# Rescheduling of the attention score matmuls and their PSUM placement in the mixer pair loop

A Trainium2 kernel in raw Bass, reviewed for correctness before it was run.

## The reference

~~~python
import math
import jax, jax.numpy as jnp
from jax import lax
import numpy as np
D_MODEL = 1024
BATCH = 1
SEQ = 512
DEPTH = 2
DEC_BATCH = 1
DEC_SEQ = 32
PAST_LEN = 256
CHUNK = 64
Q_BLOCK = 128
N_HEADS = 8
HEAD_DIM = 64
V_DIM = 2 * HEAD_DIM
ATTN_QK = N_HEADS * HEAD_DIM
ATTN_V = N_HEADS * V_DIM
D_LRU = D_MODEL
LRU_BLOCKS = 16
LRU_BW = D_LRU // LRU_BLOCKS
CONV_W = 4
LRU_C = 8.0
D_FF = 4 * D_MODEL
EPS = 1e-6
NEG = -1e30
IN_SIZES = (ATTN_QK, ATTN_QK, ATTN_QK, ATTN_QK, ATTN_V, D_LRU, D_LRU, D_MODEL, D_MODEL)
D_IN = 4 * ATTN_QK + ATTN_V + 2 * D_LRU + 2 * D_MODEL
kernel_name = "hybrid_diffattn_rglru_streaming_step"
def _rms(x, g):
    x32 = x.astype(jnp.float32)
    y = x32 * lax.rsqrt(jnp.mean(x32 * x32, axis=-1, keepdims=True) + EPS) * g.astype(jnp.float32)
    return y.astype(x.dtype)
def _alibi_slopes():
    i = jnp.arange(1, N_HEADS + 1, dtype=jnp.float32)
    return jnp.exp2(-8.0 * i / N_HEADS)
def _diff_attn(q1, q2, k1, k2, v, q_pos, k_pos, lam):
    scale = HEAD_DIM ** -0.5
    dist = jnp.abs(q_pos[:, None] - k_pos[None, :]).astype(jnp.float32)
    bias = -_alibi_slopes()[:, None, None] * dist[None]
    allowed = (k_pos[None, :] // CHUNK) <= (q_pos[:, None] // CHUNK)
    bias = jnp.where(allowed[None], bias, NEG)
    s1 = jnp.einsum('bqhd,bkhd->bhqk', q1, k1).astype(jnp.float32) * scale + bias
    s2 = jnp.einsum('bqhd,bkhd->bhqk', q2, k2).astype(jnp.float32) * scale + bias
    p = jax.nn.softmax(s1, axis=-1) - lam * jax.nn.softmax(s2, axis=-1)
    return jnp.einsum('bhqk,bkhd->bqhd', p.astype(v.dtype), v)
def _prompt_attn(q1, q2, k1, k2, v, lam):
    B, S = q1.shape[:2]
    nb = S // Q_BLOCK
    pos = jnp.arange(S, dtype=jnp.int32)
    def to_blocks(t):
        return jnp.swapaxes(t.reshape(B, nb, Q_BLOCK, N_HEADS, HEAD_DIM), 0, 1)
    def blk(args):
        a1, a2, qp = args
        return _diff_attn(a1, a2, k1, k2, v, qp, pos, lam)
    out = lax.map(blk, (to_blocks(q1), to_blocks(q2), pos.reshape(nb, Q_BLOCK)))
    return jnp.swapaxes(out, 0, 1).reshape(B, S, N_HEADS, V_DIM)
def _causal_conv(x, buf, w, b):
    T = x.shape[1]
    xp = jnp.concatenate([buf.astype(x.dtype), x], axis=1)
    y = sum(xp[:, j:j + T] * w[j] for j in range(CONV_W)) + b
    return y, xp[:, -(CONV_W - 1):]
def _rg_lru(x, w_r, b_r, w_i, b_i, lam_param, h0):
    B, T, _ = x.shape
    xb = x.reshape(B, T, LRU_BLOCKS, LRU_BW)
    r_gate = jax.nn.sigmoid((jnp.einsum('btnc,ncd->btnd', xb, w_r).reshape(B, T, D_LRU) + b_r).astype(jnp.float32))
    i_gate = jax.nn.sigmoid((jnp.einsum('btnc,ncd->btnd', xb, w_i).reshape(B, T, D_LRU) + b_i).astype(jnp.float32))
    log_a = -LRU_C * r_gate * jax.nn.softplus(-lam_param.astype(jnp.float32))
    a = jnp.exp(log_a)
    u = jnp.sqrt(-jnp.expm1(2.0 * log_a)) * (i_gate * x.astype(jnp.float32))
    u = u.at[:, 0].add(a[:, 0] * h0.astype(jnp.float32))
    def comb(left, right):
        a1, b1 = left
        a2, b2 = right
        return a1 * a2, a2 * b1 + b2
    _, h = lax.associative_scan(comb, (a, u), axis=1)
    return h.astype(x.dtype), h[:, -1]
def _layer(x, l, p, k_past, v_past, conv_buf, h0):
    B, T, _ = x.shape
    lam_init = 0.8 - 0.6 * math.exp(-0.3 * l)
    h = _rms(x, p['g_mix_pre'])
    proj = h @ p['w_in']
    idx = np.cumsum(IN_SIZES)[:-1].tolist()
    q1, q2, k1, k2, v, ux, ug, ga, gb = jnp.split(proj, idx, axis=-1)
    q1 = q1.reshape(B, T, N_HEADS, HEAD_DIM)
    q2 = q2.reshape(B, T, N_HEADS, HEAD_DIM)
    k1 = k1.reshape(B, T, N_HEADS, HEAD_DIM)
    k2 = k2.reshape(B, T, N_HEADS, HEAD_DIM)
    v = v.reshape(B, T, N_HEADS, V_DIM)
    lq1 = p['lambda_q1'].astype(jnp.float32); lk1 = p['lambda_k1'].astype(jnp.float32)
    lq2 = p['lambda_q2'].astype(jnp.float32); lk2 = p['lambda_k2'].astype(jnp.float32)
    lam = jnp.exp(jnp.sum(lq1 * lk1)) - jnp.exp(jnp.sum(lq2 * lk2)) + lam_init
    k_rows = jnp.concatenate([k1, k2], axis=2)
    if k_past is None:
        o = _prompt_attn(q1, q2, k1, k2, v, lam)
    else:
        P = k_past.shape[1]
        K = jnp.concatenate([k_past.astype(x.dtype), k_rows], axis=1)
        V = jnp.concatenate([v_past.astype(x.dtype), v], axis=1)
        q_pos = P + jnp.arange(T, dtype=jnp.int32)
        k_pos = jnp.arange(P + T, dtype=jnp.int32)
        o = _diff_attn(q1, q2, K[:, :, :N_HEADS], K[:, :, N_HEADS:], V, q_pos, k_pos, lam)
    o = _rms(o, p['g_sub']) * (1.0 - lam_init)
    branch_a = o.reshape(B, T, ATTN_V) @ p['w_branch_attn']
    uc, conv_new = _causal_conv(ux, conv_buf, p['conv_w'], p['conv_b'])
    hl, h_last = _rg_lru(uc, p['w_rg'], p['b_rg'], p['w_ig'], p['b_ig'], p['lru_lambda'], h0)
    branch_b = (hl * jax.nn.gelu(ug)) @ p['w_branch_lru']
    m = jax.nn.sigmoid(ga) * branch_a + jax.nn.sigmoid(gb) * branch_b
    x = x + _rms(m @ p['w_out'], p['g_mix_post'])
    f = jnp.square(jax.nn.relu(_rms(x, p['g_mlp_pre']) @ p['w_up'])) @ p['w_down']
    x = x + _rms(f, p['g_mlp_post'])
    return x, k_rows, v, conv_new, h_last
def setup_inputs(seed: int = 0) -> dict:
    key = jax.random.key(seed)
    ks = jax.random.split(key, 32)
    f32 = jnp.float32
    nrm = lambda k, s, sc: jax.random.normal(k, s, f32) * sc
    gain = lambda k, s: 1.0 + 0.05 * jax.random.normal(k, s, f32)
    u = jax.random.uniform(ks[20], (DEPTH, D_LRU), f32, 0.9, 0.999)
    a_base = u ** (1.0 / LRU_C)
    lru_lambda = jnp.log(a_base) - jnp.log1p(-a_base)
    return {
        'x_prompt': nrm(ks[0], (BATCH, SEQ, D_MODEL), 1.0),
        'x_sample': nrm(ks[1], (DEC_BATCH, DEC_SEQ, D_MODEL), 1.0),
        'cache_k': nrm(ks[2], (DEPTH, DEC_BATCH, PAST_LEN, 2 * N_HEADS, HEAD_DIM), 1.0),
        'cache_v': nrm(ks[3], (DEPTH, DEC_BATCH, PAST_LEN, N_HEADS, V_DIM), 1.0),
        'state_conv': nrm(ks[4], (DEPTH, DEC_BATCH, CONV_W - 1, D_LRU), 1.0),
        'state_lru': nrm(ks[5], (DEPTH, DEC_BATCH, D_LRU), 0.5),
        'w_in': nrm(ks[6], (DEPTH, D_MODEL, D_IN), D_MODEL ** -0.5),
        'lambda_q1': nrm(ks[7], (DEPTH, HEAD_DIM), 0.1),
        'lambda_k1': nrm(ks[8], (DEPTH, HEAD_DIM), 0.1),
        'lambda_q2': nrm(ks[9], (DEPTH, HEAD_DIM), 0.1),
        'lambda_k2': nrm(ks[10], (DEPTH, HEAD_DIM), 0.1),
        'g_sub': gain(ks[11], (DEPTH, V_DIM)),
        'conv_w': nrm(ks[12], (DEPTH, CONV_W, D_LRU), CONV_W ** -0.5),
        'conv_b': nrm(ks[13], (DEPTH, D_LRU), 0.01),
        'w_rg': nrm(ks[14], (DEPTH, LRU_BLOCKS, LRU_BW, LRU_BW), LRU_BW ** -0.5),
        'b_rg': nrm(ks[15], (DEPTH, D_LRU), 0.01),
        'w_ig': nrm(ks[16], (DEPTH, LRU_BLOCKS, LRU_BW, LRU_BW), LRU_BW ** -0.5),
        'b_ig': nrm(ks[17], (DEPTH, D_LRU), 0.01),
        'lru_lambda': lru_lambda,
        'w_branch_attn': nrm(ks[18], (DEPTH, ATTN_V, D_MODEL), ATTN_V ** -0.5),
        'w_branch_lru': nrm(ks[19], (DEPTH, D_LRU, D_MODEL), D_LRU ** -0.5),
        'w_out': nrm(ks[21], (DEPTH, D_MODEL, D_MODEL), D_MODEL ** -0.5),
        'w_up': nrm(ks[22], (DEPTH, D_MODEL, D_FF), D_MODEL ** -0.5),
        'w_down': nrm(ks[23], (DEPTH, D_FF, D_MODEL), D_FF ** -0.5),
        'g_mix_pre': gain(ks[24], (DEPTH, D_MODEL)),
        'g_mix_post': gain(ks[25], (DEPTH, D_MODEL)),
        'g_mlp_pre': gain(ks[26], (DEPTH, D_MODEL)),
        'g_mlp_post': gain(ks[27], (DEPTH, D_MODEL)),
    }
def reference(x_prompt, x_sample, cache_k, cache_v, state_conv, state_lru,
              w_in, lambda_q1, lambda_k1, lambda_q2, lambda_k2, g_sub,
              conv_w, conv_b, w_rg, b_rg, w_ig, b_ig, lru_lambda,
              w_branch_attn, w_branch_lru, w_out, w_up, w_down,
              g_mix_pre, g_mix_post, g_mlp_pre, g_mlp_post):
    xp, xs = x_prompt, x_sample
    pk, pv, pc, pl = [], [], [], []
    sk, sv, sc, sl = [], [], [], []
    for l in range(DEPTH):
        p = dict(w_in=w_in[l], lambda_q1=lambda_q1[l], lambda_k1=lambda_k1[l],
                 lambda_q2=lambda_q2[l], lambda_k2=lambda_k2[l], g_sub=g_sub[l],
                 conv_w=conv_w[l], conv_b=conv_b[l], w_rg=w_rg[l], b_rg=b_rg[l],
                 w_ig=w_ig[l], b_ig=b_ig[l], lru_lambda=lru_lambda[l],
                 w_branch_attn=w_branch_attn[l], w_branch_lru=w_branch_lru[l],
                 w_out=w_out[l], w_up=w_up[l], w_down=w_down[l],
                 g_mix_pre=g_mix_pre[l], g_mix_post=g_mix_post[l],
                 g_mlp_pre=g_mlp_pre[l], g_mlp_post=g_mlp_post[l])
        Bp = xp.shape[0]
        zero_buf = jnp.zeros((Bp, CONV_W - 1, D_LRU), xp.dtype)
        zero_h = jnp.zeros((Bp, D_LRU), jnp.float32)
        xp, k_r, v_r, c_n, h_n = _layer(xp, l, p, None, None, zero_buf, zero_h)
        pk.append(k_r); pv.append(v_r); pc.append(c_n); pl.append(h_n)
        xs, k_r, v_r, c_n, h_n = _layer(xs, l, p, cache_k[l], cache_v[l], state_conv[l], state_lru[l])
        sk.append(k_r); sv.append(v_r); sc.append(c_n); sl.append(h_n)
    return (xp, xs,
            jnp.stack(pk), jnp.stack(pv), jnp.stack(pc), jnp.stack(pl),
            jnp.stack(sk), jnp.stack(sv), jnp.stack(sc), jnp.stack(sl))
_drawn_inputs = setup_inputs
def setup_inputs(seed=0):
    import zlib
    import numpy as np
    out = dict(_drawn_inputs(seed))
    spreads = {}
    factors = {'lambda_q2': 3.328, 'b_rg': 29.665, 'b_ig': 8.0}
    for name, (base, spread) in spreads.items():
        noise = np.random.default_rng([zlib.crc32(name.encode()), seed]).standard_normal(out[name].shape)
        drawn = base * np.exp(spread * noise) if base else spread * noise
        out[name] = __import__('jax').numpy.asarray(drawn.astype(out[name].dtype))
    for name, factor in factors.items():
        out[name] = (out[name] * factor).astype(out[name].dtype)
    return out
~~~

## The kernel before

This version passed the check below.

Parts that the change does not touch are left out, as marked.

~~~python
import math
from contextlib import ExitStack
import concourse.bass as bass
from concourse import mybir
P = 128
ALU = mybir.AluOpType
ACT = mybir.ActivationFunctionType
F32 = mybir.dt.float32
F32R = mybir.dt.float32r
EPS = 1e-6
NHEAD = 8
HD = 64
VD = 128
CHUNK = 64
SCALE = HD ** -0.5
KT = 8
NS = 32
NP_ = 512
NT = NS + NP_
HT = NT // 2
PAST = 256
NKS = PAST + NS
CW = 4
LW = 548
LH = LW // 2
PR = 35
WR = 4
TL = 144
T_GB, T_WA, T_WL, T_WO, T_MLP = 48, 56, 64, 72, 80
(R_GPRE, R_GPOST, R_MPRE, R_MPOST, R_CW, R_CB, R_BR, R_BI, R_LAM, R_SC, R_SL) = (0, 1, 2, 3, 4, 8, 9, 10, 11, 12, 15)
NEG_DIST = 2.6e32
HW = (288, 256)
HC = (slice(0, 288), slice(288, 544))
CHUNKS = ((0,), (1,), (2, 3), (4, 5), (6, 7))
Q_ORDER = (3, 4, 1, 2, 0)
UNITS = ((0, (0,)), (0, (1,)), (1, (0,)), (1, (1,)), (2, (0, 1)), (3, (0, 1)), (4, (0, 1)))
TURN_AT = {3: 0, 4: 1, 6: 2, 7: 3, 8: 4, 10: 5, 11: 6}
WEIGH_AT = {7: 0, 8: 1, 11: 2, 12: 3}
TURNED_BY = (3, 4, 6, 7)
NU, NW = 7, 4
def need(eng, sem, value, first=False):
    if first or isinstance(value, int) and value <= 0:
        return
    eng.wait_ge(sem, value)
class TileNo:
    def __init__(self, value, slot, hi=None, held=None, deep=False, apart=0):
        self.value, self.slot, self.deep, self.apart = value, slot, deep, apart
        self.hi = (slot if deep else slot % 2) if hi is None else hi
        self.held = (0 if deep else value - 1) if held is None else held
    def __add__(self, k):
        return TileNo(self.value + k, (self.slot + k) % WR if self.slot < WR else k % WR, deep=self.deep, apart=self.apart)
    def landed(self):
        if self.slot == WR:
            return 16 * (self.apart + 1)
        return 4 * (self.value - self.slot) + (16 - 16 * self.apart if self.slot == 0 else 16)
def hybrid_encoder(nc, A, out):
    DEPTH = A["w_in"].shape[0]
    with ExitStack() as ctx:
        base = (nc.sbuf_base + 31) // 32 * 32
        arena = {}
        def at(name, shape, dt, offset):
            size = 4
            for s in shape[1:]:
                size *= s
            assert offset + size <= nc.sbuf_usable_end, (name, offset + size)
            arena[name] = (offset, size)
            return nc.alloc_sbuf_tensor_at(name, shape, dt, offset=offset)
        top = [base]
        def room(nbytes):
            o = top[0]
            top[0] += (nbytes + 31) // 32 * 32
            assert top[0] <= nc.sbuf_usable_end, top[0] - nc.sbuf_usable_end
            return o
        def sb(name, shape, dt=F32):
            size = 4
            for s in shape[1:]:
                size *= s
            return at(name, shape, dt, room(size))
        def sem(name):
            return ctx.enter_context(nc.semaphore(name))
        TILE = NT * 4
        X = sb("X", [P, KT, NT])
        W_RAW_AT = room(WR * KT * P * 4)
        w_raw = at("w_raw", [P, WR, KT, P], F32, W_RAW_AT)
        w_lo = at("w_lo", [P, WR, KT, P], F32R, W_RAW_AT)
        W_HI_AT = room(2 * KT * P * 4)
        S_AT = room(14592)
# ... lines 88 to 110 left out
        T = sb("T", [P, 2, NT])
        H_AT = room(2 * KT * TILE)
# ... lines 113 to 116 left out
        BIG = room(4 * KT * TILE)
        O = at("O", [P, KT, NT], F32, BIG)
        o_lo = at("o_lo", [P, KT, NT], F32R, BIG)
        h_sample = at("h_sample", [P, KT, 2, NS], F32R, BIG + 7 * TILE)
        L = at("L", [P, KT, NT], F32, BIG + KT * TILE)
        l_lo = at("l_lo", [P, KT, NT], F32R, BIG + KT * TILE)
        GA = at("GA", [P, KT, NT], F32, BIG + 2 * KT * TILE)
# ... lines 124 to 126 left out
        GB = at("GB", [P, KT, NT], F32, BIG + 3 * KT * TILE)
        u_hi = at("u_hi", [P, KT, NT], F32R, BIG)
        u_lo = at("u_lo", [P, KT, NT], F32R, BIG + KT * TILE)
        MIX_AT, QUARTER = BIG + 2 * KT * TILE, 4 * HT * 4
# ... lines 131 to 138 left out
        V_AT = room(5 * 256 * 4 * 2 + 8192)
# ... lines 140 to 146 left out
        Y = at("Y", [P, KT, NT], F32, V_AT)
# ... lines 148 to 153 left out
        R_AT = room(7 * 552 * 4)
        U = at("U", [P, 2, 552], F32, R_AT)
# ... lines 156 to 182 left out
        PJ = ctx.enter_context(nc.psum_tensor("PJ", [P, 2, 2, 512], F32))
        PX = ctx.enter_context(nc.psum_tensor("PX", [P, 4, 512], F32))
# ... lines 185 to 206 left out
        past_landed, past_turned, pk_hi_ready, pk_lo_ready, pv_hi_ready, pv_lo_ready = map(
            sem, ("past_landed", "past_turned", "pk_hi_ready", "pk_lo_ready", "pv_hi_ready", "pv_lo_ready"))
        bias_ready, scores_done, biased, max_ready, exp_done, norm_step, p_ready = map(
            sem, ("bias_ready", "scores_done", "biased", "max_ready", "exp_done", "norm_step", "p_ready"))
        p_turned, pt_hi_ready, pt_lo_ready, pv_done, o_placed = map(
            sem, ("p_turned", "pt_hi_ready", "pt_lo_ready", "pv_done", "o_placed"))
        o_squared, o_ssq, o_rs, o_normed, o_hi_ready, o_lo_ready = map(
            sem, ("o_squared", "o_ssq", "o_rs", "o_normed", "o_hi_ready", "o_lo_ready"))
        wg_zero, wg_landed, hist_ready, conv_first, conv_step, gates_done, lru_act, lru_step = map(
            sem, ("wg_zero", "wg_landed", "hist_ready", "conv_first", "conv_step", "gates_done", "lru_act", "lru_step"))
# ... lines 217 to 253 left out
        def out_tile(l, i):
            return TileNo(TL * l + T_WO + i, i % WR, deep=True, apart=2 * l + 1)
        def mlp_tile(l, j):
            n = TL * l + T_MLP + j
            if j == 0:
                return TileNo(n, WR, WR, 0, deep=True, apart=2 * l + 1)
            return TileNo(n, j % WR, deep=True, apart=2 * l + 2)
        def up_tile(l, i):
            return mlp_tile(l, i if i < 4 else 8 * (i // 4) - 4 + i % 4 + 2 * (i % 4 > 1))
        def down_tile(l, c, d):
            if c < 6:
                return mlp_tile(l, 8 * c + 6 + d + 2 * (d > 1))
            return mlp_tile(l, ((54, 55, 58, 62), (59, 60, 61, 63))[c - 6][d])
        def pair_no(l, c, q):
            return 12 * l + 2 * (c - 2) + q
        def down_no(l, c, d):
            return 30 * l + (4 * c + d if c < 7 else 27 + d)
        w_quarters = w_raw[:].rearrange("p s (g k) n -> p (s g) (k n)", g=2)
        def trio_bank(j, h):
            return PJ[:, j, h, 0:HW[h]] if j < 2 else PX[:, 2 + h, 0:HW[h]]
        def x_count(S):
            return 10 * (S - 1)
        def x_whole(S):
            return 10 * S
        def squares(l, s):
            return 20 * l + 10 * s
        def sums(l, s):
            return 18 * l + 9 * s
        def halves(t):
            return t.rearrange("p (a b) -> p a b", a=2)
        def cols(g):
            return slice(0, P) if g == 0 else slice(NS + P * (g - 1), NS + P * g)
        def q_shape(qi):
            qs = Q_ORDER[qi]
            return (NS, NKS) if qs == 0 else (P, P * qs)
        def s1_at(qi, u):
            nr, w = q_shape(qi)
            o = (384 * u, 768 + 512 * u, P * u, 256 + 256 * u, 768 + NKS * u)[qi]
            return s1[0:nr, o:o + w]
        def s2_at(qi, u):
            nr, w = q_shape(qi)
            return s2[0:nr, w * u:w * u + w]
        def turned_width(t):
            qi, heads = UNITS[t]
            return len(heads) * (3 * NS if Q_ORDER[qi] == 0 else P * Q_ORDER[qi])
        def turned_block(t, i, kt):
            qs = Q_ORDER[UNITS[t][0]]
            w, n = (NS, 3) if qs == 0 else (P, qs)
            return slice(w * (n * i + kt), w * (n * i + kt) + w)
        def wide_pt(p, u, lo):
            if u == 1:
                flat = (pt_lo if lo else pt_hi)[:]
            else:
                flat = (l_lo if lo else m_lo)[:, 2 * p:2 * p + 2, :].rearrange("p a b -> p (a b)")[:, 0:1024]
            return flat.rearrange("p (k c) -> p k c", k=4)
        def narrow_pt(lo):
            return (pt_lo if lo else pt_hi)[:, 0:768].rearrange("p (u c) -> p u c", u=2)
        def sample_pt(lo):
            return (pt_lo if lo else pt_hi)[:, 768:768 + 6 * NS]
        def by_head(flat):
            return flat.rearrange("p (u c) -> p u c", u=2)
        def pt_part(p, t, lo):
            qi, heads = UNITS[t]
            qs = Q_ORDER[qi]
            if qs == 0:
                return sample_pt(lo)
            if qs < 3:
                return narrow_pt(lo)[:, :, 0:P] if qs == 1 else narrow_pt(lo)[:, :, P:3 * P]
            return wide_pt(p, heads[0], lo)[:, 0:qs, P * (qs - 3):P * (qs - 2)]
        def turned_part(t):
            qi, heads = UNITS[t]
            qs = Q_ORDER[qi]
            flat = PX[:, 2, 0:turned_width(t)]
            return flat if qs == 0 else flat.rearrange("p (k c) -> p k c", k=2 if qs < 3 else qs)
        def rr(p):
            return rr_end[:] if p == 3 else L[:, 2 * p + 2, :]
        def v_rows_at(p):
            return GA[:, 2 * p:2 * p + 2, :].rearrange("p a b -> p (a b)")[:, 0:4 * 256].rearrange("p (g c) -> p g c", g=4)
        def v_sample_at(p):
            return L[0:NS, 2 * p + 1, 0:256]
        def proj(n):
            return PJ[:, n.slot % 2, :, 0:HT]
        def pre_gain(S, k):
            return first_gain[:, k:k + 1] if S == 0 else gain(S // 2, k, R_MPRE if S % 2 else R_GPRE)
        def x_bank(g, b):
# ... lines 339 to 341 left out
        SMALL = [(row, name) for row, name in (
# ... lines 343 to 438 left out
        def _(pool):
# ... lines 440 to 468 left out
            def load_past(l, p):
# ... lines 470 to 472 left out
                if p > 0:
                    need(pool, lru_step, 24 * (g - 1), first=p == 1)
                elif l > 0:
                    pool.wait_ge(x_new, x_whole(2 * l))
                else:
# ... lines 478 to 555 left out
        def _(pe):
# ... lines 557 to 577 left out
            H = (h_hi, h_lo)
# ... lines 579 to 612 left out
            def trio(S, tiles):
                l = S // 2
                n, n1, n2 = tiles
                for h in range(2):
                    for k in range(KT):
# ... lines 618 to 625 left out
                        if k == 0 and S > 0:
# ... lines 627 to 629 left out
                            else:
                                pe.wait_ge(evacuated, n.value)
                        elif k == 0 and h == 0:
                            tile_in(n1)
                        mm = half_gemm(n1, H, 0, trio_bank(1, h), h, (k,))
# ... lines 635 to 684 left out
            def turn_k(l, p, m):
# ... lines 686 to 691 left out
                for grp in range(5):
                    o = PX[:, 1, 0:P] if grp == 0 else PX[:, 0, P * (grp - 1):P * grp]
                    mm = pe.transpose(o, T[:, m % 2, cols(grp)], ident[:])
                mm.then_inc(k_turned, 1)
            def turn_past(l, p):
# ... lines 697 to 699 left out
                for m in range(2):
                    for a in range(2):
                        mm = pe.transpose(PX[:, 2, 256 * m + P * a:256 * m + P * a + P], pk_raw[:, a, m, :], ident[:])
                mm.then_inc(past_turned, 1)
            def v_groups(l, p, grps):
                n, n1 = pair_tile(l, p, 4), pair_tile(l, p, 5)
                assert n.hi == 0 or n.hi == 1
                his = w_hi[:, n.hi:3:2 - n.hi, :, :]
                los = w_lo[:, n.slot:n.slot + 2, :, :]
                for grp in grps:
                    if grp == 1:
                        tile_in(n1)
                        pe.wait_ge(evacuated, n.value - (3 if p == 0 else 1))
                    if grp == 0:
                        if p == 0:
                            pe.wait_ge(h_sample_ready, l + 1)
                        pe.wait_ge(evacuated, n.value)
                    at_ = PJ[:, 1, 0, 0:256] if grp == 0 else PJ[:, 0, (grp - 1) // 2, 256 * ((grp - 1) % 2):][:, 0:256]
                    o = at_.rearrange("p (u c) -> p u c", u=2)
                    for k in range(KT):
                        w = (his[:, :, k, :], los[:, :, k, :])
                        if grp == 0:
                            both = h_sample[:, k, :, :].rearrange("p a t -> p (a t)")
                            if k < KT - 1:
                                pe.matmul(o[0:2 * NS], both, w[0], start=k == 0, stop=False)
                            mm = pe.matmul(o[0:NS], h_hi[:, k, 0:NS], w[1], start=False, stop=False)
                            if k == KT - 1:
                                mm = pe.matmul(o[0:2 * NS], both, w[0], start=False, stop=True)
                            continue
                        for a, b in ((0, 0), (0, 1), (1, 0)):
                            mm = pe.matmul(o, H[a][:, k, cols(grp)], w[b], start=k == 0 and a + b == 0, stop=k == KT - 1 and a == 1)
                    if grp in (2, 4):
                        mm.then_inc(v_bank_done, 1)
                    if grp == 0:
                        mm.then_inc(tile_done, 2)
            def scores(l, p, s):
                g = 4 * l + p
                sg, qs, m = 10 * g + s, Q_ORDER[s // 2], s % 2
                if s == 0:
                    pe.wait_ge(qk_lo_ready, 4 * g + 4)
                    pe.wait_ge(pk_lo_ready, g + 1)
                    pe.wait_ge(k_staged, 2 * g + 2)
                need(pe, biased, 2 * sg, first=p + s == 0)
                QK = (qk_hi, qk_lo)
                PK = (pk_hi, pk_lo)
                R = (slice(0, HD), slice(HD, 2 * HD))
                if qs == 0:
                    for a, b in ((0, 0), (0, 1), (1, 0)):
                        for u in range(2):
                            pe.matmul(PX[:, u, 0:PAST], QK[a][R[u], m, 0:P], PK[b][R[u], m, :], start=a + b == 0, stop=a == 1)
                    for a, b in ((0, 0), (0, 1), (1, 0)):
                        for u in range(2):
                            mm = pe.matmul(PX[:, u, PAST:NKS], QK[a][R[u], m, 0:P], QK[b][R[u], 2 + m, 0:NS], start=a + b == 0, stop=a == 1)
                else:
                    kw = P * qs
                    for a, b in ((0, 0), (0, 1), (1, 0)):
                        for u in range(2):
                            mm = pe.matmul(PX[:, u, 0:kw], QK[a][R[u], m, cols(qs)], QK[b][R[u], 2 + m, NS:NS + kw], start=a + b == 0, stop=a == 1)
                mm.then_inc(scores_done, 1)
            def turn_p(l, p, t):
                g = 4 * l + p
                qi, heads = UNITS[t]
                qs = Q_ORDER[qi]
                pe.wait_ge(p_ready, 10 * g + 2 * qi + heads[-1] + 1)
                need(pe, pt_lo_ready, NU * g + t, first=p + t == 0)
                if t == 0 and p > 0:
                    pe.wait_ge(o_rs, 4 * g - 1)
                if qs == 0:
                    own_wait(pe)
                for i, u in enumerate(heads):
                    src = s1_at(qi, u)
                    for kt in range(3 if qs == 0 else qs):
                        o = turned_block(t, i, kt)
                        if qs > 0:
                            mm = pe.transpose(PX[:, 2, o], src[:, P * kt:P * kt + P], ident[:])
                        elif kt < 2:
                            mm = pe.transpose(PX[:, 2, o], src[:, P * kt:P * kt + P], ident[0:NS, 0:NS])
                        else:
                            mm = pe.transpose(PX[0:NS, 2, o], src[:, PAST:NKS], ident[0:NS, 0:NS])
                mm.then_inc(p_turned, 1)
            def weigh_v(l, p, v):
                g = 4 * l + p
                if v == 0:
                    pe.wait_ge(v_lo_ready, 2 * g + 2)
                    pe.wait_ge(pv_lo_ready, g + 1)
                pe.wait_ge(pt_lo_ready, NU * g + TURNED_BY[v])
                need(pe, o_placed, NW * g + v, first=p + v == 0)
                V, PV = (v_hi, v_lo), (pv_hi, pv_lo)
                passes = ((0, 0), (0, 1), (1, 0))
                if v < 2:
                    for kt in range(4):
                        c = slice(0, 2 * P) if kt < 3 else slice(P, 2 * P)
                        for a, b in passes:
                            mm = pe.matmul(PX[:, 3, c], V[a][:, 1 + kt, v, :], wide_pt(p, v, b)[:, kt, c], start=kt + a + b == 0, stop=kt == 3 and a == 1)
                elif v == 2:
                    for u in range(2):
                        for kt in range(2):
                            for a, b in passes:
                                mm = pe.matmul(PX[:, 3, 2 * P * u + P * kt:2 * P * u + 2 * P], V[a][:, 1 + kt, u, :],
                                               narrow_pt(b)[:, u, (0, 2 * P)[kt]:(2 * P, 3 * P)[kt]], start=kt + a + b == 0, stop=kt == 1 and a == 1)
# ... lines 800 to 810 left out
            U = (u_hi, u_lo)
# ... lines 812 to 818 left out
            def down(l, c, d):
# ... lines 820 to 822 left out
                for m in range(2):
                    o = [PJ[:, m, h, 0:HT] for h in range(2)]
                    if c == 0 and d in (0, 2):
                        pe.wait_ge(evacuated, n.value - 1 + m)
                    elif m == 0:
                        pe.wait_ge(column_added, free)
                    else:
# ... lines 830 to 905 left out
            for l in range(DEPTH):
                for p in range(4):
                    g = 4 * l + p
                    n, n1, n2, n3 = (pair_tile(l, p, i) for i in range(4))
                    if p == 0:
                        trio(2 * l, (n, n1, n2))
                        fourth(2 * l, n3)
                        pe.wait_ge(x_rs, 6 * l + 4)
                        for grp in range(5):
                            mm = pe.matmul(PX[:, 0, 2 * grp:2 * grp + 2], rs[:, cols(grp)], ident[:, 0:2], start=True, stop=True)
                        mm.then_inc(rs_turned, 1)
                    else:
                        gemm(n, H, 0, 0, n.value - 1)
                        weigh_v(l, p - 1, NW - 1)
                        turn_past(l, p)
                        gemm(n1, H, 0, 1, n.value)
                        pe.wait_ge(pk_lo_ready, g + 1)
                        gates(l, p - 1, 0)
                        gemm(n2, H, 0, 0, n.value + 1)
                        sub_ssq(l, p - 1, 0)
                        gemm(n3, H, 0, 1, n.value + 2, ks=range(0, 4))
                        turn_k(l, p, 0)
                        gemm(n3, H, 0, 1, n.value + 2, ks=range(4, 8))
                    v_groups(l, p, (1,))
                    if p > 0:
                        pe.wait_ge(o_rs, 4 * g - 3)
                        pe.wait_ge(k_staged, 2 * g + 1)
                        gates(l, p - 1, 1)
                    if p == 0:
                        pe.wait_ge(rs_tok_ready, l + 1)
                        turn_k(l, p, 0)
                    v_groups(l, p, (2,))
                    turn_k(l, p, 1)
                    v_groups(l, p, (3,))
                    if p == 0:
                        turn_past(l, p)
                    else:
                        sub_ssq(l, p - 1, 1)
                    v_groups(l, p, (4, 0))
                    for j in range(12):
                        i = pair_tile(l, p, 6 + j // 2)
                        gemm(i, H, 0, i.slot % 2, i.value - 1, ks=range(4 * (j % 2), 4 * (j % 2) + 4))
                        if j in WEIGH_AT:
                            weigh_v(l, p, WEIGH_AT[j])
                        if j < 10:
                            scores(l, p, j)
                        if j in TURN_AT:
                            turn_p(l, p, TURN_AT[j])
                g = 4 * l + 3
                for i in range(8):
                    n = gate_b_tile(l, i)
                    gemm(n, H, 0, n.slot % 2, n.value - 1)
                    if i == 0:
                        weigh_v(l, 3, NW - 1)
                        pe.wait_ge(o_placed, NW * (g + 1))
                    if i == 1:
                        gates(l, 3, 0)
                    if i == 2:
                        sub_ssq(l, 3, 0)
                    if i == 4:
                        pe.wait_ge(o_rs, 2 * (2 * g) + 1)
                        gates(l, 3, 1)
                    if i == 5:
                        sub_ssq(l, 3, 1)
                for first, src, ready in ((T_WA, (o_hi, o_lo), o_lo_ready), (T_WL, (l_hi, l_lo), l_lo_ready)):
                    with pe.Fori(0, KT // 4) as r:
                        for j in range(4):
                            n = mixer_tile(l, first, r, j)
                            gemm(n, src, 0, j % 2, n.value - 1, waits=(ready, 8 * l + 1) if j == 0 else None)
                M = (m_hi, m_lo)
                for i in range(6):
                    n = out_tile(l, i)
                    gemm(n, M, 0, i % 2, n.value - 1, waits=(m_lo_ready, 8 * l + 1) if i == 0 else None)
                n, n1 = out_tile(l, 6), out_tile(l, 7)
                tile_in(n)
                pe.wait_ge(evacuated, n.value - 1)
                half_gemm(n, M, 0, trio_bank(0, 0), 0, range(KT)).then_inc(half_done, 1)
                tile_in(n1)
                pe.wait_ge(evacuated, n.value)
                half_gemm(n1, M, 0, trio_bank(1, 0), 0, range(KT)).then_inc(half_done, 1)
                half_gemm(n, M, 0, trio_bank(0, 1), 1, range(0, 4))
                y_half_sum(l, 0, 0)
                half_gemm(n, M, 0, trio_bank(0, 1), 1, range(4, 8)).then_inc(tile_done, 1)
                half_gemm(n1, M, 0, trio_bank(1, 1), 1, range(KT)).then_inc(tile_done, 1)
                trio(2 * l + 1, [mlp_tile(l, j) for j in range(3)])
                fourth(2 * l + 1, mlp_tile(l, 3))
                for q in range(2):
                    for i in range(4 + 2 * q, 6 + 2 * q):
# ... lines 994 to 1014 left out
            for grp in range(5):
                for half in range(2):
# ... lines 1017 to 1023 left out
                    for k in range(4):
                        mm = pe.transpose(out_bank(grp, half)[:, P * k:P * k + P], X[:, 4 * half + k, cols(grp)], ident[:])
                    mm.then_inc(out_turned, 1)
        @block.scalar
        def _(act):
# ... lines 1029 to 1052 left out
            def y_rs_half(l, s, h):
                Y_ = 2 * l + s
# ... lines 1055 to 1096 left out
            def renew(l, s):
                S = 2 * l + s + 1
# ... lines 1099 to 1131 left out
            def stage_k(l, p, m):
# ... lines 1133 to 1135 left out
                if m == 0:
                    need(act, pv_done, NW * g, first=p == 0)
                act.activation(stage[0:NS, m, 0, :], PX[0:NS, 1, 0:P], ACT.Copy)
                act.activation(stage[:, m, 1:5, :], PX[:, 0, :].rearrange("p (g c) -> p g c", c=P), ACT.Copy).then_inc(k_staged, 1)
# ... lines 1140 to 1151 left out
            def exponents(l, p, s):
                qi, m = s // 2, s % 2
                nr, b = q_shape(qi)[0], qi % 2
                act.wait_ge(max_ready, 10 * (4 * l + p) + s + 1)
                for u in range(2):
                    buf = s1_at(qi, u) if m == 0 else s2_at(qi, u)
                    act.activation(buf, buf, ACT.Exp, bias=neg_mx[0:nr, b, 2 * m + u:2 * m + u + 1], scale=SCALE,
                                   accum_out=lsum[0:nr, b, 2 * m + u:2 * m + u + 1]).then_inc(exp_done, 1)
            def p_split(l, p, t):
                g = 4 * l + p
                act.wait_ge(p_turned, NU * g + t + 1)
                if t == 0:
                    act.wait_ge(v_stored, 32 * (g + 1))
                    act.wait_ge(v_lo_ready, 2 * g + 2)
                    need(act, pv_done, NW * g, first=p == 0)
                    need(act, lru_step, 24 * g)
                if t == 4:
                    act.wait_ge(pv_done, NW * g + 2)
                if t == 6:
                    to, own, turned = by_head(sample_pt(0)), by_head(sample_pt(0)), by_head(turned_part(t))
# ... lines 1172 to 1176 left out
            def place_o(l, p, v):
                act.wait_ge(pv_done, NW * (4 * l + p) + v + 1)
                if v < 2:
                    act.activation(O[:, 2 * p + v, cols(3).start:cols(4).stop], PX[:, 3, 0:2 * P], ACT.Copy).then_inc(o_placed, 1)
                else:
                    c = slice(cols(1).start, cols(2).stop) if v == 2 else slice(0, NS)
                    act.activation(O[:, 2 * p:2 * p + 2, c], PX[:, 3, 0:2 * (c.stop - c.start)].rearrange("p (u c) -> p u c", u=2),
                                   ACT.Copy).then_inc(o_placed, 1)
            def next_bias(l, p):
                by = 0.25 if p < 3 else 64.0
                act.wait_ge(biased, 20 * (4 * l + p + 1))
                act.activation(bias_p[:], bias_p[:], ACT.Copy, scale=by).then_inc(bias_ready, 1)
                act.activation(bias_s[:], bias_s[:], ACT.Copy, scale=by).then_inc(bias_ready, 1)
# ... lines 1190 to 1219 left out
            def sub_square(l, p, u):
                g2 = 2 * (4 * l + p) + u
                act.wait_ge(o_placed, NW * (4 * l + p + 1))
                need(act, o_ssq, g2, first=p + u == 0)
                act.activation(sq_o[:], O[:, 2 * p + u, :], ACT.Square).then_inc(o_squared, 1)
            def sub_log(l, p, u):
                g2 = 2 * (4 * l + p) + u
                act.wait_ge(o_ssq, g2 + 1)
                need(act, o_normed, g2, first=p + u == 0)
                act.activation(halves(rr(p)), PX[:, 2:4, 0:HT], ACT.Ln, scale=1.0 / VD, bias=eps_col[:, 0:1]).then_inc(o_rs, 1)
            def sub_exp(l, p, u):
                g2 = 2 * (4 * l + p) + u
                act.wait_ge(o_rs, 2 * g2 + 1)
                act.activation(rr(p), rr(p), ACT.Exp, scale=-0.5).then_inc(o_rs, 1)
            def up_plain(l, i):
                n = up_tile(l, i)
# ... lines 1236 to 1295 left out
            def place_x(g):
                act.wait_ge(x_turned, 2 * g)
                act.activation(X[:, 0:4, cols(g)], x_bank(g, 0).rearrange("p (k c) -> p k c", k=4), ACT.Copy).then_inc(x_in_act, 1)
            act.dma_start(gain_row[:], A["g_mix_pre"][0].rearrange("(k p) -> k p", p=P)).then_inc(gain_landed, 16)
            for row, name in SMALL[:4]:
# ... lines 1301 to 1335 left out
            for l in range(DEPTH):
                for p in range(4):
                    for i in range(5):
# ... lines 1339 to 1356 left out
                        if i == 0 and p > 0:
                            place_o(l, p - 1, NW - 1)
                            past_split(l, p)
                            sub_square(l, p - 1, 0)
# ... lines 1361 to 1396 left out
                for i in range(8):
# ... lines 1398 to 1412 left out
                    if i == 0:
                        place_o(l, 3, NW - 1)
                        sub_square(l, 3, 0)
                        split_hi(gate_b_tile(l, 2))
# ... lines 1417 to 1509 left out
            for grp in range(5):
                nr = NS if grp == 0 else P
                for half in range(2 if grp < 3 else 1):
                    act.wait_ge(out_turned, 2 * grp + half + 1)
                    act.activation(y_out[0:nr, grp, half, :], out_bank(grp, half)[0:nr, :], ACT.Copy).then_inc(out_placed, 1)
        @block.vector
        def _(dve):
# ... lines 1517 to 1535 left out
            def x_chunk(l, s, h, c):
                Y_ = 2 * l + s
# ... lines 1538 to 1547 left out
            def renew(l, s):
                S = 2 * l + s + 1
# ... lines 1550 to 1651 left out
            def u_tile(l, p, u):
                g2 = 2 * (4 * l + p) + u
                n = TileNo(TL * l, 0) + (12 * p + 6 + u)
                f = 2 * p + u
                dve.tensor_copy(U[:, u, 0:3], par[:, f, 16 * l + R_SC:16 * l + R_SC + 3])
                dve.memset(U[:, u, PR:PR + 3], 0.0)
                dve.memset(U[:, u, 550:552], 0.0)
                dve.wait_ge(tile_done, n.value + 1)
                dve.tensor_tensor(U[:, u, 3:3 + NS], PJ[:, n.slot % 2, 0, 0:NS], rs[:, 0:NS], ALU.mult)
                dve.tensor_tensor(U[:, u, 38:38 + HT - NS], PJ[:, n.slot % 2, 0, NS:HT], rs[:, NS:HT], ALU.mult)
                dve.tensor_tensor(U[:, u, 38 + HT - NS:38 + NP_], PJ[:, n.slot % 2, 1, 0:HT], rs[:, HT:NT], ALU.mult).then_inc(evacuated, 1)
            def gated_tile(l, p, i):
                g = 4 * l + p
                if i < 2:
                    dve.wait_ge(k_turned, 2 * g + i + 1)
                    dve.wait_ge(qk_lo_ready, 4 * g + 3 + i)
                else:
                    dve.wait_ge(gelu_done, 2 * g + i - 1)
                times_rs(T[:, i % 2, :], TileNo(TL * l, 0) + (12 * p + 8 + i))
            def first_bias():
                dve.tensor_scalar(bias_s[:, 0, :], bias_s[:, 1, :], -0.5 / SCALE, None, ALU.mult)
                dve.tensor_scalar(bias_p[:, 0, :], bias_p[:, 1, :], -0.5 / SCALE, None, ALU.mult)
                dve.tensor_scalar(bias_s[:, 1, :], bias_s[:, 1, :], -0.25 / SCALE, None, ALU.mult).then_inc(bias_ready, 1)
                dve.tensor_scalar(bias_p[:, 1, :], bias_p[:, 1, :], -0.25 / SCALE, None, ALU.mult).then_inc(bias_ready, 1)
            def bias_max(l, p, s):
                g = 4 * l + p
                sg, qi, m = 10 * g + s, s // 2, s % 2
                nr, w = q_shape(qi)
                b = qi % 2
                if s == 0:
                    dve.wait_ge(bias_ready, 2 * g + 2)
                    dve.wait_ge(stored[0], 32 * (g + 1))
                    dve.wait_ge(stored[1], 32 * (g + 1))
                    need(dve, o_ssq, 2 * g, first=p == 0)
                    need(dve, p_turned, NU * g, first=p == 0)
                    need(dve, pv_done, NW * g, first=p == 0)
                if m == 0 and qi > 1:
                    dve.wait_ge(p_turned, NU * g + (1, 2, 4)[qi - 2])
                need(dve, p_ready, 10 * g + 2 * qi - 2 * (1 - m), first=p == 0 and s < 3)
                dve.wait_ge(scores_done, sg + 1)
                own_wait(dve)
                for u in range(2):
                    dve.tensor_tensor_reduce(out=s1_at(qi, u) if m == 0 else s2_at(qi, u), in0=PX[0:nr, u, 0:w],
                                             in1=bias_s[:, u, :] if nr == NS else bias_p[:, u, NP_ - w:NP_],
                                             scale=1.0, scalar=-3.0e38, op0=ALU.add, op1=ALU.max,
                                             accum_out=mx[0:nr, b, 2 * m + u:2 * m + u + 1]).then_inc(biased, 1)
                dve.wait_ge(biased, 2 * sg + 2)
                dve.tensor_scalar(neg_mx[0:nr, b, 2 * m:2 * m + 2], mx[0:nr, b, 2 * m:2 * m + 2], -SCALE, None, ALU.mult).then_inc(max_ready, 1)
            def combine(l, p, qi):
                g = 4 * l + p
                nr, b = q_shape(qi)[0], qi % 2
                n = 4 * (5 * g + qi)
                dve.wait_ge(exp_done, n + 4)
                dve.reciprocal(rl[0:nr, b, :], lsum[0:nr, b, :]).then_inc(norm_step, 1)
                dve.wait_ge(norm_step, n + 1)
                dve.tensor_scalar(rl2[0:nr, b, :], rl[0:nr, b, 2:4], neg_lam[0:nr, l:l + 1], None, ALU.mult).then_inc(norm_step, 1)
                for u in range(2):
                    dve.tensor_scalar(s1_at(qi, u), s1_at(qi, u), rl[0:nr, b, u:u + 1], None, ALU.mult).then_inc(norm_step, 1)
                for u in range(2):
                    dve.wait_ge(norm_step, n + 3 + u)
                    dve.scalar_tensor_tensor(out=s1_at(qi, u), in0=s2_at(qi, u), scalar=rl2[0:nr, b, u:u + 1], in1=s1_at(qi, u),
                                             op0=ALU.mult, op1=ALU.add).then_inc(p_ready, 1)
            def p_split(l, p, t):
                if t == 1:
                    dve.wait_ge(p_ready, 10 * (4 * l + p) + 4)
                dve.wait_ge(pt_hi_ready, NU * (4 * l + p) + t + 1)
                if t == 6:
                    hi, lo, turned = by_head(sample_pt(0)), by_head(sample_pt(1)), by_head(turned_part(t))
                    dve.tensor_tensor(hi[NS:2 * NS, :, 2 * NS:], turned[0:NS, :, 2 * NS:], hi[0:NS, :, 2 * NS:].bitcast(F32), ALU.subtract)
                    dve.tensor_tensor(lo[:, :, 0:2 * NS], turned[:, :, 0:2 * NS], hi[:, :, 0:2 * NS].bitcast(F32), ALU.subtract).then_inc(pt_lo_ready, 1)
                    return
                dve.tensor_tensor(pt_part(p, t, 1), turned_part(t), pt_part(p, t, 0).bitcast(F32), ALU.subtract).then_inc(pt_lo_ready, 1)
            def past_lo(l, p):
                dve.wait_ge(pk_hi_ready, 4 * l + p + 1)
                dve.tensor_tensor(pk_lo[:], PX[:, 2, :].rearrange("p (m c) -> p m c", m=2), pk_hi[:].bitcast(F32), ALU.subtract).then_inc(pk_lo_ready, 1)
            def conv(l, p, u):
                g2, f = 2 * (4 * l + p) + u, 2 * p + u
                dve.wait_ge(conv_first, g2 + 1)
                for j in range(1, CW):
                    if j > 1:
                        dve.wait_ge(conv_step, 3 * g2 + j - 1)
                    dve.scalar_tensor_tensor(out=uc[:], in0=U[:, u, j:j + LW], scalar=gain(l, f, R_CW + j), in1=uc[:],
                                             op0=ALU.mult, op1=ALU.add).then_inc(conv_step, 1)
            def lru_a(l, p, u):
                g2 = 2 * (4 * l + p) + u
# ... lines 1737 to 1759 left out
            def sub_norm(l, p, u):
                g2 = 2 * (4 * l + p) + u
                f = 2 * p + u
                dve.wait_ge(o_rs, 2 * g2 + 2)
                dve.scalar_tensor_tensor(out=O[:, f, :], in0=O[:, f, :], scalar=gs[:, l:l + 1], in1=rr(p), op0=ALU.mult, op1=ALU.mult).then_inc(o_normed, 1)
            def up_plain(l, i):
# ... lines 1766 to 1895 left out
            def place_x(g):
# ... lines 1897 to 1900 left out
                dve.wait_ge(x_turned, 2 * g + 1)
                dve.tensor_copy(X[:, 4:8, cols(g)], x_bank(g, 1).rearrange("p (k c) -> p k c", k=4)).then_inc(x_in_dve, 1)
            place_x(0)
            place_x(1)
# ... lines 1905 to 2160 left out
_INS = ["x_prompt", "x_sample", "cache_k", "cache_v", "state_conv", "state_lru", "w_in", "lambda_q1", "lambda_k1", "lambda_q2",
        "lambda_k2", "g_sub", "conv_w", "conv_b", "w_rg", "b_rg", "w_ig", "b_ig", "lru_lambda", "w_branch_attn", "w_branch_lru",
        "w_out", "w_up", "w_down", "g_mix_pre", "g_mix_post", "g_mlp_pre", "g_mlp_post"]
def kernel(**inputs):
# ... lines 2165 to 2170 left out
    for name in _INS:
        a = _np.ascontiguousarray(inputs[name])
        arrays[f"in_{name}"] = a
        args[name] = nc.dram_tensor(f"in_{name}", a.shape, _mybir.dt.from_np(a.dtype), kind="ExternalInput").ap()
    L = inputs["w_in"].shape[0]
# ... lines 2176 to 2179 left out
    out = {name: nc.dram_tensor(f"out_{name}", shape, _mybir.dt.float32, kind="ExternalOutput").ap() for name, shape in outs}
# ... lines 2181 to 2184 left out
~~~

## The change

The change lets the tensor engine run ahead of the vector engine on attention scores. The second map of the first query group moves to PSUM banks 2 and 3. The second maps of the two narrow query groups use the upper half of banks 0 and 1, beside the first maps. A `SCORES_AT` table issues such score pairs back to back between projection half-tiles, so a second map no longer waits until the first has been biased and reduced.

~~~diff
--- before.py
+++ after.py
@@ -33,8 +33,9 @@
 HC = (slice(0, 288), slice(288, 544))
 CHUNKS = ((0,), (1,), (2, 3), (4, 5), (6, 7))
 Q_ORDER = (3, 4, 1, 2, 0)
 UNITS = ((0, (0,)), (0, (1,)), (1, (0,)), (1, (1,)), (2, (0, 1)), (3, (0, 1)), (4, (0, 1)))
+SCORES_AT = {0: (0, 1), 2: (2,), 3: (3,), 4: (4, 5), 6: (6, 7), 8: (8,), 9: (9,)}
 TURN_AT = {3: 0, 4: 1, 6: 2, 7: 3, 8: 4, 10: 5, 11: 6}
 WEIGH_AT = {7: 0, 8: 1, 11: 2, 12: 3}
 TURNED_BY = (3, 4, 6, 7)
 NU, NW = 7, 4
@@ -292,8 +293,12 @@
             return s1[0:nr, o:o + w]
         def s2_at(qi, u):
             nr, w = q_shape(qi)
             return s2[0:nr, w * u:w * u + w]
+        def score_at(s, u):
+            if s == 1:
+                return PX[:, 2 + u, :]
+            return PX[:, u, 256:512] if s in (5, 7) else PX[:, u, :]
         def turned_width(t):
             qi, heads = UNITS[t]
             return len(heads) * (3 * NS if Q_ORDER[qi] == 0 else P * Q_ORDER[qi])
         def turned_block(t, i, kt):
@@ -738,9 +743,14 @@
                 if s == 0:
                     pe.wait_ge(qk_lo_ready, 4 * g + 4)
                     pe.wait_ge(pk_lo_ready, g + 1)
                     pe.wait_ge(k_staged, 2 * g + 2)
-                need(pe, biased, 2 * sg, first=p + s == 0)
+                if s == 1:
+                    if p > 0:
+                        pe.wait_ge(o_rs, 4 * g - 1)
+                    need(pe, o_placed, NW * g, first=g == 0)
+                elif s not in (5, 7):
+                    need(pe, biased, 2 * sg, first=p + s == 0)
                 QK = (qk_hi, qk_lo)
                 PK = (pk_hi, pk_lo)
                 R = (slice(0, HD), slice(HD, 2 * HD))
                 if qs == 0:
@@ -753,9 +763,9 @@
                 else:
                     kw = P * qs
                     for a, b in ((0, 0), (0, 1), (1, 0)):
                         for u in range(2):
-                            mm = pe.matmul(PX[:, u, 0:kw], QK[a][R[u], m, cols(qs)], QK[b][R[u], 2 + m, NS:NS + kw], start=a + b == 0, stop=a == 1)
+                            mm = pe.matmul(score_at(s, u)[:, 0:kw], QK[a][R[u], m, cols(qs)], QK[b][R[u], 2 + m, NS:NS + kw], start=a + b == 0, stop=a == 1)
                 mm.then_inc(scores_done, 1)
             def turn_p(l, p, t):
                 g = 4 * l + p
                 qi, heads = UNITS[t]
@@ -946,10 +956,10 @@
                         i = pair_tile(l, p, 6 + j // 2)
                         gemm(i, H, 0, i.slot % 2, i.value - 1, ks=range(4 * (j % 2), 4 * (j % 2) + 4))
                         if j in WEIGH_AT:
                             weigh_v(l, p, WEIGH_AT[j])
-                        if j < 10:
-                            scores(l, p, j)
+                        for s in SCORES_AT.get(j, ()):
+                            scores(l, p, s)
                         if j in TURN_AT:
                             turn_p(l, p, TURN_AT[j])
                 g = 4 * l + 3
                 for i in range(8):
@@ -1690,9 +1700,9 @@
                 need(dve, p_ready, 10 * g + 2 * qi - 2 * (1 - m), first=p == 0 and s < 3)
                 dve.wait_ge(scores_done, sg + 1)
                 own_wait(dve)
                 for u in range(2):
-                    dve.tensor_tensor_reduce(out=s1_at(qi, u) if m == 0 else s2_at(qi, u), in0=PX[0:nr, u, 0:w],
+                    dve.tensor_tensor_reduce(out=s1_at(qi, u) if m == 0 else s2_at(qi, u), in0=score_at(s, u)[0:nr, 0:w],
                                              in1=bias_s[:, u, :] if nr == NS else bias_p[:, u, NP_ - w:NP_],
                                              scale=1.0, scalar=-3.0e38, op0=ALU.add, op1=ALU.max,
                                              accum_out=mx[0:nr, b, 2 * m + u:2 * m + u + 1]).then_inc(biased, 1)
                 dve.wait_ge(biased, 2 * sg + 2)
~~~

## The check

The check is the build for the chip, then a run in the instruction-level simulator with its race detector on. The run must end, and the outputs must be finite and agree with the reference within bounds. The ways it can end:

A. it passes
B. a data race: two accesses to the same memory (SBUF, PSUM or DRAM) that nothing orders, a PSUM bank conflict among them
C. a semaphore race: a wait that different increments can meet, or an increment or clear that is not ordered with a wait and can change what the wait sees
D. deadlock or hang: instructions wait on each other for ever, whether the build finds the cycle, the simulator stops, or the run times out
E. NaN or inf turns up in an output or on the way
F. wrong values: finite, but they differ from the reference by more than the check allows
G. a read of memory that was never written or still holds another tile's data, or an access out of bounds
H. the build refuses the kernel: no space, an operand or instruction that the hardware rules do not allow, or a check of the builder such as low-precision accumulation
I. the chip stops the program with an error

## The review, before the run

**Least trusted: s = 5 and s = 7, sharing banks 0 and 1 with s = 4 and s = 6.**
`score_at` gives s = 4 `PX[:, u, :]`, of which kw = 128 columns are used. It gives s = 5 `PX[:, u, 256:512]`, so columns 256:384. PX is `[P, 4, 512]` F32, so each `PX[:, u, :]` is exactly one 2 KiB bank. The byte ranges are disjoint, but bank and partitions are the same. For s = 6 and 7 the ranges are 0:256 and 256:512, again one bank.

The ordering is as follows.
- s = 4 ends with `mm.then_inc(scores_done, 1)`.
- The tensor engine goes straight into s = 5, because `elif s not in (5, 7)` skips the `biased` wait.
- The vector engine's `bias_max` for s = 4 waits only for `scores_done >= sg + 1`, which s = 4 alone meets. It then reads `score_at(4, u)[0:nr, 0:w]`.
- The other waits at s = 4 (`p_turned` for t = 0, issued at j = 3, and `p_ready`) say nothing about s = 5.

With g = 0, scores_done = 5 releases the vector read of banks 0 and 1. The six s = 5 matmuls into those banks are bounded by nothing until scores_done = 6. The s = 6/7 pair repeats this at scores_done = 7. Over eight pairs that makes sixteen unordered write/read windows.

The Trainium skill's PSUM page says a tensor write and a vector read in one bank and 32-partition quadrant collide even at different columns, and nothing arbitrates. The old code waited on `biased` before every next score group of a layer. Other shared-bank uses, such as `v_groups`, signal only after the last group in the bank. Waiting for `sg + 2` on the first map would have closed the window.

**s = 1 in banks 2 and 3.**
- Earlier users include `turn_past` (bank 2), `sub_ssq` (read by `sub_log` from `PX[:, 2:4, 0:HT]`), `weigh_v` (bank 3) and the trio's third tile.
- s = 0 precedes it and waits for `pk_lo_ready`, which closes bank 2's past keys.
- `o_rs >= 4g - 1` is the first increment of `sub_log` for u = 1 of pair g - 1, which closes the sums. `o_placed >= 4g` closes `weigh_v`.
- For p = 0, `qk_lo_ready` and `k_staged` imply the trio tile was evacuated.
- Next writer: `turn_p` t = 0 needs `p_ready >= 10g + 1`. `combine` needs all four exponents, which follow the s = 1 reduction. Safe. `weigh_v` comes later still.

**Other reuse of banks 0 and 1.**
s = 2 waits for `biased >= 2(10g + 2)`, covering s = 0 and 1. s = 4, 6 and 8 wait for 2(10g + 4), 2(10g + 6) and 2(10g + 8). No live score bytes are overwritten.

**Counts.**
`SCORES_AT` emits 0 to 9 once each and in order. That keeps ten `scores_done` increments and twenty `biased` increments per pair, so the `sg` formulas still hold.

**Deadlock.**
Every score is issued at its old j or earlier, and most waits are the same or fewer. The one wait that moves earlier is `o_rs`, from t = 0 at j = 3 to j = 0. Its matmul, `sub_ssq(l, p - 1, 1)`, is issued before the j loop. The scalar engine's position for `sub_log` is in omitted lines, so a small risk remains.

**Shapes and operands.**
Widths 384, 128 and 256 fit their slices. The sample path still writes `PX[:, u, 0:288]`, and `score_at` for s = 8 and 9 reads the same place. Each reduction has one PSUM input.

**Accumulation bits.**
The s = 5 start clears the bits of the bank, not its data. The s = 4 group has finished by then, so its values survive, as they do for paired groups in `v_groups`.

**Numerics and SBUF.**
Operands, pass order, `s1`/`s2` regions and bias slices are unchanged.

A 12%, B 78%, C 1%, D 5%, E 0.5%, F 1.5%, G 1%, H 0.5%, I 0.5%.
Forecast: B.

## The result

The version failed with a data race.

~~~text
PsumBankConflict: PSUM bank conflict (core 0): DVE READ(PX) and the earlier PE WRITE(PX) both use PSUM bank 4, partitions 0-31, and nothing orders them: the earlier instruction is PE instruction #536 and engine DVE is only synchronized with PE instructions through #531. Two engines may not access one 2048-byte PSUM bank within the same 32-partition quadrant at the same time, reads included and whether or not their bytes overlap (here partitions 0-127 on PE and 0-127 on DVE): the bank is one single-ported RAM per partition and the hardware does not arbitrate. On trn2 the NEFF runs to completion and NRT reports TRAINIUM_NC_ERROR_TYPE_PSUM_COLLISION (NRT_EXEC_COMPLETED_WITH_ERR, code 1004), a colliding read can return corrupted data and a colliding Activation or DVE write is mostly dropped; measured for every pairing of a PE write, an Activation read or write and a DVE read or write in one block, clean across quadrants and across banks. Order the two with a semaphore wait, or put them on different banks. (neuron-cc's scheduler fences such pairs, in a pass concourse does not run; Tile serializes the accesses to each PSUM bank.)
Prior Instruction I-2198 :  PE Matmult out=[dt.float32@PX_set+256:[[2048, 128], [1, 128]]] in=[dt.float32r@qk_hi_87_set+1664:[[2176, 64], [1, 128]], dt.float32r@qk_lo_88_set+576:[[2176, 64], [1, 128]]] start_tensor_calc=False stop_tensor_calc=True tile_size=(64, 128) tile_position=(0, 0) 
Current Instruction I-20894 : DVE TENSOR_TENSOR_REDUCE_ADD_MAX out=[dt.float32@s1_112_set:[[1792, 128], [1, 128]], dt.float32@mx_67_set:[[8, 128], [1, 1]]] in=[dt.float32@PX_set:[[2048, 128], [1, 128]], dt.float32@bias_p_58_set+384:[[1024, 128], [1, 128]], -300000000000000000000000000000000000000, 1] isa_opcode=174 verify=True op_name=TENSOR_TENSOR_REDUCE_ADD_MAX rd1_en=True subdim=0 shape=CustomDveShape.TTSS imm2=0.0 row=2 perf_max=0 stateful=False 
~~~

## The repair

A later version passed the same check. Against the failing version:

~~~diff
--- before.py
+++ after.py
@@ -1692,19 +1692,19 @@
                     dve.wait_ge(bias_ready, 2 * g + 2)
                     dve.wait_ge(stored[0], 32 * (g + 1))
                     dve.wait_ge(stored[1], 32 * (g + 1))
                     need(dve, o_ssq, 2 * g, first=p == 0)
                     need(dve, p_turned, NU * g, first=p == 0)
                     need(dve, pv_done, NW * g, first=p == 0)
                 if m == 0 and qi > 1:
                     dve.wait_ge(p_turned, NU * g + (1, 2, 4)[qi - 2])
                 need(dve, p_ready, 10 * g + 2 * qi - 2 * (1 - m), first=p == 0 and s < 3)
-                dve.wait_ge(scores_done, sg + 1)
+                dve.wait_ge(scores_done, sg + (2 if s in (4, 6) else 1))
                 own_wait(dve)
                 for u in range(2):
                     dve.tensor_tensor_reduce(out=s1_at(qi, u) if m == 0 else s2_at(qi, u), in0=score_at(s, u)[0:nr, 0:w],
                                              in1=bias_s[:, u, :] if nr == NS else bias_p[:, u, NP_ - w:NP_],
                                              scale=1.0, scalar=-3.0e38, op0=ALU.add, op1=ALU.max,
                                              accum_out=mx[0:nr, b, 2 * m + u:2 * m + u + 1]).then_inc(biased, 1)
                 dve.wait_ge(biased, 2 * sg + 2)
                 dve.tensor_scalar(neg_mx[0:nr, b, 2 * m:2 * m + 2], mx[0:nr, b, 2 * m:2 * m + 2], -SCALE, None, ALU.mult).then_inc(max_ready, 1)
             def combine(l, p, qi):
~~~

## Why

**The two accesses.** The message's operands name both sides.

- The read is at `PX_set` with 128 columns, with `bias_p` at +384 and output at `s1` +0. In `bias_max`, `NP_ - w` = 384 gives w = 128. The `s1` output means m = 0, and +0 means u = 0. This is the s = 4 reduction, first head.
- The write is at `PX_set+256` with 128 columns and `tile_position=(0, 0)`. That is `PX[:, 0, 256:512][:, 0:128]`, the placement `score_at` gives s = 5, u = 0.
- Its operands agree. A row of `qk_hi` and `qk_lo` is 2176 elements, or four blocks of 544. `qk_hi` +1664 is 3 · 544 + 32, so block `2 + m` with m = 1, from column `NS`. `qk_lo` +576 is 544 + 32, so block m = 1 at `cols(1)`. With `stop_tensor_calc=True` this is the last pass, a = 1, b = 0.

**The order.** At j = 4 the table entry `4: (4, 5)` issues both score groups with nothing between them.

1. The tensor engine finishes s = 4 and its last matmul raises `scores_done` to 10g + 5.
2. For s = 5 the line `elif s not in (5, 7):` skips the wait on `biased`, so its six matmuls follow at once.
3. The vector engine at s = 4 has sg = 10g + 4. Its line `dve.wait_ge(scores_done, sg + 1)` is met by 10g + 5.
4. It reads columns 0:128 of `PX[:, 0, :]` while s = 5 may be writing columns 256:384 of the same bank.

The instruction numbers fit. If s = 4 ends at #531, the six matmuls of s = 5 are #532 to #537, with u running fastest. The fifth, #536, is the third pass with u = 0, exactly the printed matmul.

In the version before, `need(pe, biased, 2 * sg, first=p + s == 0)` kept every later score group of a layer behind the previous reduction. The change dropped that wait for s = 5 and s = 7, whose columns are disjoint from those of s = 4 and s = 6, but the exclusion is per bank and quadrant, not per column.

**The repair.** One line changes:

`dve.wait_ge(scores_done, sg + (2 if s in (4, 6) else 1))`

At s = 4 it waits for 10g + 6, the end of s = 5. At s = 6 it waits for 10g + 8, the end of s = 7. The read therefore starts after both halves of the bank are written.

The next writer of the bank is s = 6, or s = 8 after the second pair. Its kept `need(pe, biased, 2 * sg, ...)` waits for both reductions, so the bank passes from one engine to the other as a whole.

This is a cure, not a silenced check: a real semaphore edge covers the reported pair. It cannot deadlock by itself, since s = 5 and s = 7 wait for nothing the vector engine does in between.

**Unchanged by the repair.** The `s == 1` branch, the placement of s = 1 in banks 2 and 3, the `SCORES_AT` loop and `score_at` itself stand unchanged in the passing version.

**Not settled.** The message reports one conflict. That s = 6 and s = 7 leave the same window follows from the same arithmetic, but no printed message shows it. The message does not print which layer or pair was executing.

## On a chip

Yes, it can do harm. The PSUM page of the Trainium skill reports, measured on trn2, that a tensor write and a vector read in one bank and quadrant collide even at disjoint columns, ending the run with status 1004 and possibly giving the reader wrong data. Whether these two instructions would actually overlap in time on a chip is not shown, but nothing in the code keeps them apart.

## The review in hindsight

The forecast was right in letter and place. The deciding step was to set byte ranges aside and compare banks: "The byte ranges are disjoint, but bank and partitions are the same." The review then put the number released by s = 4, scores_done = 5 at g = 0, against the vector engine's `sg + 1` and saw that s = 5 had no bound before 6.

It also named the wait that the repair uses, `sg + 2` on the first map, which the repair applies at s = 4 and s = 6. The risk it left open, the earlier `o_rs` wait that might deadlock, is closed by the repaired version, which keeps that wait and passes.

Its sentence that `o_rs` is the one wait that moves earlier was incomplete. The wait for `o_placed` at `NW * g`, which `weigh_v` made for v = 0 at j = 7, also moves to s = 1 at j = 0; the passing version keeps it there.

Another step rested on less than a quoted line: that for p = 0 `qk_lo_ready` and `k_staged` imply the trio tile was evacuated. The evacuation code is left out above, and the passing version shows the placement did no harm in that run.

## What to carry to other kernels

When two results are packed into one PSUM bank so that the producer can run ahead, check ordering by bank and 32-partition quadrant, not by columns. Check that the consumer of the first result waits for the last of the packed writes, or that the second write waits for that read, or that the two results lie in different banks or quadrants. Check the next writer of the bank against both reads as well. When a change removes a producer's wait, take the semaphore value that releases each reader and list which later writes into that bank it leaves uncovered.
